# A change to a kernel

A Trainium2 kernel in raw Bass. Each change is traced through the code before it is run; then its result is given, and at the end why.

## The inputs

From the reference program:

~~~python
D_MODEL = 1024
BATCH = 1
SEQ = 1024
DEPTH = 1
PLE_DIM = 256
D_MIX = D_MODEL
GDN_HEADS = 4
GDN_DK = 128
GDN_DV = 128
GDN_QK_W = GDN_HEADS * GDN_DK
GDN_V_W = GDN_HEADS * GDN_DV
GDN_CONV = 4
GDN_CHUNK = 64
CONF_CH = D_MIX - GDN_V_W
CONF_WIDTH = 31
N_GROUPS = 8
EXPERTS_PER_GROUP = 8
N_EXPERTS = N_GROUPS * EXPERTS_PER_GROUP
TOP_K = 2
D_EXPERT = 256
MOE_BLOCK = 128
EPS = 1e-6
IN_COLS = 2 * GDN_QK_W + 2 * GDN_V_W + 2 * GDN_HEADS + 2 * CONF_CH
kernel_name = 'hybrid_gdn_conformer_hmoe_block'
_drawn_inputs = setup_inputs
def setup_inputs(seed: int = 0) -> dict:
    key = jax.random.key(seed)
    ks = jax.random.split(key, 24)
    f32 = jnp.float32
    def nrm(k, shape, scale):
        return jax.random.normal(k, shape, f32) * scale
    def gain(k, shape):
        return 1.0 + 0.05 * jax.random.normal(k, shape, f32)
    dt = jnp.exp(jax.random.uniform(ks[5], (DEPTH, GDN_HEADS), f32, np.log(1e-3), np.log(1e-1)))
    return {
        'x': nrm(ks[0], (BATCH, SEQ, D_MODEL), 1.0),
        'p': nrm(ks[1], (DEPTH, BATCH, SEQ, PLE_DIM), 1.0),
        'g_mix': gain(ks[2], (DEPTH, D_MODEL)),
        'w_in': nrm(ks[3], (DEPTH, D_MODEL, IN_COLS), D_MODEL ** -0.5),
        'w_conv_qkv': nrm(ks[4], (DEPTH, GDN_CONV, 2 * GDN_QK_W + GDN_V_W), GDN_CONV ** -0.5),
        'a_log': jnp.log(jax.random.uniform(ks[6], (DEPTH, GDN_HEADS), f32, 1.0, 16.0)),
        'dt_bias': dt + jnp.log(-jnp.expm1(-dt)),
        'g_gdn_out': gain(ks[7], (DEPTH, GDN_DV)),
        'b_glu': nrm(ks[8], (DEPTH, 2 * CONF_CH), 0.02),
        'w_conv_dw': nrm(ks[9], (DEPTH, CONF_WIDTH, CONF_CH), CONF_WIDTH ** -0.5),
        'b_conv_dw': nrm(ks[10], (DEPTH, CONF_CH), 0.02),
        'ln_conv_g': gain(ks[11], (DEPTH, CONF_CH)),
        'ln_conv_b': nrm(ks[12], (DEPTH, CONF_CH), 0.02),
        'w_out': nrm(ks[13], (DEPTH, D_MIX, D_MODEL), D_MIX ** -0.5),
        'g_moe': gain(ks[14], (DEPTH, D_MODEL)),
        'w_group_router': nrm(ks[15], (DEPTH, D_MODEL, N_GROUPS), D_MODEL ** -0.5),
        'w_expert_router': nrm(ks[16], (DEPTH, D_MODEL, N_EXPERTS), D_MODEL ** -0.5),
        'w_up': nrm(ks[17], (DEPTH, N_EXPERTS, D_MODEL, 2 * D_EXPERT), D_MODEL ** -0.5),
        'w_down': nrm(ks[18], (DEPTH, N_EXPERTS, D_EXPERT, D_MODEL), D_EXPERT ** -0.5),
        'g_ple': gain(ks[19], (DEPTH, D_MODEL)),
        'w_ple_gate': nrm(ks[20], (DEPTH, D_MODEL, D_MODEL), D_MODEL ** -0.5),
        'w_ple_proj': nrm(ks[21], (DEPTH, PLE_DIM, D_MODEL), PLE_DIM ** -0.5),
        'g_final': gain(ks[22], (D_MODEL,)),
    }
def setup_inputs(seed=0):
    import zlib
    import numpy as np
    out = dict(_drawn_inputs(seed))
    spreads = {}
    factors = {'b_glu': 3.714, 'ln_conv_b': 4.496, 'g_ple': 6.908}
    for name, (base, spread) in spreads.items():
        noise = np.random.default_rng([zlib.crc32(name.encode()), seed]).standard_normal(out[name].shape)
        drawn = base * np.exp(spread * noise) if base else spread * noise
        out[name] = __import__('jax').numpy.asarray(drawn.astype(out[name].dtype))
    for name, factor in factors.items():
        out[name] = (out[name] * factor).astype(out[name].dtype)
    return out
~~~

## The kernel

This version passes the check below. Parts that the changes do not touch are left out, as marked.

~~~python
from contextlib import ExitStack
import concourse.bass as bass
from concourse import mybir
P = 128
F32 = mybir.dt.float32
F32R = mybir.dt.float32r
F16 = mybir.dt.float16
BF16 = mybir.dt.bfloat16
I32 = mybir.dt.int32
ALU = mybir.AluOpType
ACT = mybir.ActivationFunctionType
AX = mybir.AxisListType
ds = bass.ds
# ... lines 14 to 18 left out
    def __init__(self, sem, names, credit=False):
        self.sem, self.names, self.next = sem, list(names), 0
# ... lines 21 to 28 left out
    def sem_at(self, name, i=0):
        return self.sem, self.base + i * len(self.names) + self.names.index(name) + 1
def hybrid_block_kernel(nc, x, p, g_mix, w_in, w_conv_qkv, a_log, dt_bias, g_gdn_out, b_glu,
                        w_conv_dw, b_conv_dw, ln_conv_g, ln_conv_b, w_out, g_moe, w_group_router,
                        w_expert_router, w_up, w_down, g_ple, w_ple_gate, w_ple_proj, g_final, out):
    T, D = x.shape[1], x.shape[2]
    NT, NJ = T // P, D // P
    H, DK = a_log.shape[1], g_gdn_out.shape[1]
# ... lines 37 to 39 left out
    KC, CF = w_conv_dw.shape[1], w_conv_dw.shape[2]
    NC_ = CF // P
# ... lines 42 to 45 left out
    NE = w_expert_router.shape[2]
    C = 64
    NOV = 2 * T // C
    NPR = NE // 2
    NIP = NPR + NOV + 1
    y_rows = nc.dram_tensor("y_rows", (2 * T, D), F32, kind="Internal").ap()
    top = ExitStack()
    G2 = range(2)
    def sb(name, shape, dt=F32, ctx=None):
        return (ctx or top).enter_context(nc.sbuf_tensor(name, shape, dt))
    def psum(name, shape, dt=F32, ctx=None):
        return (ctx or top).enter_context(nc.psum_tensor(name, shape, dt))
    def sem(name):
        return top.enter_context(nc.semaphore(name))
# ... lines 60 to 63 left out
    def mm3(ps, lhs, rhs, first, last):
        for k, (a, b) in enumerate(((0, 0), (0, 1), (1, 0))):
            ins = nc.tensor.matmul(ps, lhs[a], rhs[b], start=first and k == 0, stop=last and k == 2)
        return ins
    with top:
        ident = sb("ident", [P, P])
        vecT = sb("vecT", [P, 2, P])
# ... lines 71 to 76 stand in the diff
        BS = 8
        ones, tri, negm, blk8 = (sb(n, [P, P], ctx=masks) for n in ("ones", "tri", "negm", "blk8"))
        lev = sb("lev", [P, 3, P], ctx=masks)
        dl8 = sb("dl8", [P, BS], ctx=masks)
        mhalf, phalf = (sb(n, [P, 2 * H], ctx=masks) for n in ("mhalf", "phalf"))
        n1ctx = ExitStack()
        n1 = [sb("n1_hi", [P, NJ, T], F32R, n1ctx), sb("n1_lo", [P, NJ, T], F32R, n1ctx)]
# ... lines 84 to 86 left out
        tables = ExitStack()
        def at_right(name, shape, dt=F32):
            return tables.enter_context(nc.sbuf_tensor(name, shape, dt, side="right"))
        TH = NT * H
        NP2 = NT // 2
        F4 = [P, H, P]
        HF = [slice(0, 512), slice(512, 1024)]
# ... lines 94 to 98 left out
        ss, rs, mh = (at_right(n, [P, NT]) for n in ("ss", "rs", "mh"))
        wbraw = at_right("wbraw", [P, NJ, 2 * H])
        wba = at_right("wba", [P, NJ, 4 * H], F32R)
        taps_only = ExitStack()
        def for_taps(name, shape, dt=F32):
            return taps_only.enter_context(nc.sbuf_tensor(name, shape, dt, side="right"))
        upad = for_taps("upad", [P, KC - 1 + T])
        gate, odd = for_taps("gate", [P, T]), for_taps("odd", [P, T])
        cin = [for_taps(f"cin{c}", [P, KQ - 1 + T]) for c in "qkv"]
# ... lines 108 to 113 stand in the diff
        R0 = KQ * NQ
        BGLU = lambda m: vecT[:, 1, R0 + m:R0 + m + 1]
        BDW = lambda m: vecT[:, 1, R0 + 2 * NC_ + m:R0 + 2 * NC_ + m + 1]
        LNG = lambda m: vecT[:, 1, ds(R0 + 3 * NC_ + m, 1)]
        LNB = lambda m: vecT[:, 1, ds(R0 + 4 * NC_ + m, 1)]
        GOUT = vecT[:, 1, R0 + 5 * NC_:R0 + 5 * NC_ + 1]
        RV = R0 + 5 * NC_ + 1
# ... lines 121 to 140 left out
        a_sq, a_hi, a_wh, a_drain = (sem("act_" + n) for n in ("sq", "hi", "wh", "drain"))
        v_xn, v_lo, v_low, v_u, v_tap, v_conv = (sem("dve_" + n) for n in ("xn", "lo", "low", "u", "tap", "conv"))
        p_T = sem("pe_T")
        g_steps = Steps(sem("pool_steps"), [f"{n}{t}" for t in range(NT) for n in ("ms", "rs")] + [f"GT{t}" for t in range(NT)])
# ... lines 145 to 150 left out
        a_one = Steps(sem("act_one"), both("silk", "kt", "sqk", "silq", "silv", "sqq", "y8"))
# ... lines 152 to 154 left out
        with ExitStack() as c1:
            xs = qkvT[:, 0:NT, :]
            junk = zT[:, 0, :]
            xn = [zT[:, 1 + s, :] for s in range(2)]
            gB = zT[:, 3, :]
# ... lines 160 to 190 left out
            def _(act):
# ... lines 192 to 216 left out
                def drain(b):
                    i, ps = num[b], ps_b[bank(b)]
# ... lines 219 to 294 left out
            def _(pool):
                done = 0
# ... lines 297 to 438 left out
                    dve.wait_ge(*v_steps.sem_at("sp"))
# ... lines 440 to 525 left out
            def _(pe):
# ... lines 527 to 543 left out
                def part(b, h, js):
                    w, ps = wslot(b), ps_b[bank(b)]
# ... lines 546 to 559 left out
                def strength(n):
                    t, k = divmod(n, 2 * NJ)
                    tok = slice(t * P, (t + 1) * P)
# ... lines 563 to 571 left out
                def mixed_block(b):
# ... lines 573 to 575 left out
                    w, ps = wslot(b), ps_b[bank(b)]
# ... lines 577 to 630 left out
                part(NB - 1, 0, last_js)
                sums(6)
                sums(7)
# ... lines 634 to 639 stand in the diff
        NWO = 4
        s_wo = s_x[0:NWO]
        wo_raw = [qkvT[:, NT + s, :] for s in range(NWO)]
        p_one = Steps(sem("pe_one"), both("tk", "tq", "tv"))
        p_prod = Steps(sem("pe_prod"), both("KK", "QK"))
        p_lr = Steps(sem("pe_lr"), ["LR"] + both("Y8"))
        p_two = Steps(sem("pe_two"), both("U3", "X3", "Y3", "U4", "X4", "Y4", "U5", "X5", "Y5", "U6", "Y6")
                      + [f"{n}{g}" for g in G2 for n in ("kS", "AR", "dS", "o")])
        p_ty = Steps(sem("pe_ty"), both("ty"))
        a_two = Steps(sem("act_two"), both("U3", "U4", "U5", "U6", "Y6") + ["zs0", "zs1"]
                      + [f"va{g}" for g in G2] + both("sqo"))
        elim = [f"{n}{m}" for m in range(BS - 1, 0, -1) for n in ("et", "ex")]
        v_one = Steps(sem("dve_one"), ["ms", "rc", "bk"])
# ... lines 653 to 657 left out
        g_one = Steps(sem("pool_one"), both("d8") + ["sk"] + both("dt", "m3") + ["kg0", "x80", "x81", "kg1"] + both("m4", "qd"))
        g_two = Steps(sem("pool_two"), both("m5") + both("Sg") + [f"{n}{g}" for g in G2 for n in ("mo", "ro")])
        n_sq, n_rs = sem("norm_sq"), sem("norm_rs")
        p_nrm = Steps(sem("pe_nrm"), ["sum0", "var0"] + [f"{n}{i - k}" for i in range(1, NP2) for n, k in (("sum", 0), ("row", 1), ("var", 0))] + [f"row{NP2 - 1}"])
        v_nrm = Steps(sem("dve_nrm"), ["sa0", "sb0", "dev0", "qa0", "qb0", "dg0", "sv0", "ms0"] + [f"{n}{i - k}" for i in range(1, NP2) for n, k in (("sa", 0), ("sb", 0), ("nrm", 1), ("dev", 0), ("qa", 0), ("qb", 0), ("dg", 0), ("sv", 0), ("ms", 0))] + [f"nrm{NP2 - 1}"])
        with ExitStack() as c4:
# ... lines 664 to 666 left out
            ssk, ssq, msk, rck, brk, skr, eqs, sos, mos, ros = (sb("tok_" + n, [P, NT, H], ctx=c4)
                                                               for n in ("ssk", "ssq", "ms", "rc", "bk", "sk", "eq", "so", "mo", "ro"))
            kt, vb, QKT = ([two(f"{n}{s}") for s in G2] for n in ("kt", "vb", "QKT"))
            LT, d8, kg, X, Y, U = (two(n) for n in ("LT", "d8", "kg", "X", "Y", "U"))
            on = d8
            ml = [two(f"ml{s}") for s in G2]
# ... lines 673 to 686 left out
            A = [[psum(f"ps_ga{g}{n}", F4, ctx=c4) for n in G2] for g in G2]
            lent = [A[1][n][:].rearrange("p h c -> p (h c)") for n in G2]
            n_mean, n_var = lent[0][:, 0:2 * P], lent[1][:, 0:2 * P]
            n_rows = [lent[i == NP2 - 1][:, 2 * P:4 * P] for i in range(NP2)]
            Bk = [psum(f"ps_gb{n}", F4, ctx=c4) for n in range(4)]
            LRF = A[0][1][:].rearrange("p h c -> p (h c)")[:, 0:sum(EN)]
# ... lines 693 to 697 left out
            blk = c4.enter_context(nc.Block())
            def query_bank(i, g):
                return Bk[2 + g] if i else A[1][g]
            def tile_of(i, g):
                return 2 * i + g
            def rows(i, g):
                t = 2 * i + g
                return slice(H * t, H * t + H)
            def tok(i, g):
                t = 2 * i + g
                return slice(t * P, (t + 1) * P)
            def heads_of(i, g, n):
                part = slice(H * n, H * (n + 1))
                return qkvs[g][:, part, :] if i else qkvT[:, part, tok(0, g)]
            def columns(i):
                return slice(2 * P * i, 2 * P * (i + 1))
            def pair_cols(t, i):
                return t[:, 2 * i:2 * i + 2, :]
# ... lines 716 to 723 stand in the diff
                    n = "qkv".index(c)
                    for g in G2:
                        if i:
                            act.wait_ge(*(p_one.sem_at(f"tv{g}", i - 1) if c == "v" else p_prod.sem_at(f"QK{g}", i - 1)))
                            if c != "v":
                                act.wait_ge(*g_one.sem_at(f"{'kg' if c == 'k' else 'qd'}{g}", i - 1))
                        nc.scalar.activation(heads_of(i, g, n), qkvT[:, H * n:H * (n + 1), tok(i, g)],
                                             ACT.Silu).then_inc(*a_one(f"sil{c}{g}"))
                def keys(i):
                    for g in G2:
                        act.wait_ge(*p_one.sem_at(f"tk{g}", i))
                        if i >= 2:
                            act.wait_ge(*p_two.sem_at(f"dS{g}", i - 2))
                        nc.scalar.activation(kt[i % 2][g][:], Bk[g][:], ACT.Copy).then_inc(*a_one(f"kt{g}"))
                def squares(i, c):
                    for g in G2:
                        act.wait_ge(*p_one.sem_at(f"t{c}{g}", i))
                        if c == "k":
                            act.wait_ge(*a_one.sem_at(f"kt{g}", i))
# ... lines 743 to 746 left out
                        last.then_inc(*a_one(f"sq{c}{g}"))
                def blocks(i):
                    for g in G2:
                        act.wait_ge(*p_lr.sem_at(f"Y8{g}", i))
                        if i:
                            act.wait_ge(*p_two.sem_at(f"AR{g}", i - 1))
                        nc.scalar.activation(Y[g][:], A[g][0][:], ACT.Copy).then_inc(*a_one(f"y8{g}"))
                def kept(i, l):
                    for g in G2:
                        act.wait_ge(*p_two.sem_at(f"U{l}{g}", i))
                        if l == 3 and i:
                            act.wait_ge(*a_two.sem_at(f"sqo{g}", i - 1))
                        if l < 6:
                            for c in CK:
                                last = nc.scalar.activation(U[g][c, :, c], A[g][1][c, :, c], ACT.Copy)
                            last.then_inc(*a_two(f"U{l}{g}"))
                        else:
                            nc.scalar.activation(U[g][CK[1], :, CK[0]], A[g][0][CK[1], :, CK[1]], ACT.Copy).then_inc(*a_two(f"U{l}{g}"))
                def corner(i):
                    for g in G2:
                        act.wait_ge(*p_two.sem_at(f"Y6{g}", i))
                        nc.scalar.activation(Y[g][CK[0], :, CK[1]], A[g][1][CK[0], :, CK[0]], ACT.Copy, scale=-1.0).then_inc(*a_two(f"Y6{g}"))
                def gates(i):
                    for g in G2:
                        nc.scalar.activation(zT[:, :, tok(i, g)], zT[:, :, tok(i, g)], ACT.Silu).then_inc(*a_two(f"zs{g}"))
                def channel_squares(i):
                    act.wait_ge(*v_nrm.sem_at(f"dev{i}"))
                    if i:
                        act.wait_ge(*p_nrm.sem_at(f"row{i - 1}"))
                    nc.scalar.activation(sqn[:], convT[:, :, columns(i)], ACT.Square, scale=float(CF) ** -0.5).then_inc(n_sq, 1)
                def channels_out(i):
                    act.wait_ge(*v_nrm.sem_at(f"nrm{i}"))
                    for m in range(NC_):
                        nc.scalar.activation(convT[:, m, columns(i)], convT[:, m, columns(i)], ACT.Silu, scale=LNG(m), bias=LNB(m))
                def solved(i, g):
                    act.wait_ge(*v_two.sem_at(f"ve{g}", i))
                    if g:
                        act.wait_ge(*p_two.sem_at("o0", i))
                    elif i:
                        act.wait_ge(*p_two.sem_at("o1", i - 1))
                    nc.scalar.activation(va[:], Bk[1][:], ACT.Copy).then_inc(*a_two(f"va{g}"))
                def out_squares(i, g):
                    act.wait_ge(*p_two.sem_at(f"o{g}", i))
                    for h in range(H):
# ... lines 791 to 812 stand in the diff
                turned(0, "v")
                squares(0, "q")
                blocks(0)
                for i in range(NP2):
                    ahead = i + 1 < NP2
                    levels(i, ahead)
                    solved(i, 0)
# ... lines 820 to 831 stand in the diff
                    for g in G2:
                        if i:
                            pool.wait_ge(*v_cor.sem_at(f"cr{g}", i - 1))
                        if i >= 2:
                            pool.wait_ge(*p_ty.sem_at(f"ty{g}", i - 2))
                        nc.gpsimd.tensor_tensor(d8[g][:], dti[:, rows(i, g), :], blk8[:].unsqueeze(1).to_broadcast(F4), ALU.mult).then_inc(*g_one(f"d8{g}"))
                    pool.wait_ge(*v_one.sem_at("ms", i))
                    nc.gpsimd.tensor_tensor(pair_cols(skr, i), pair_cols(msk, i), phalf[:].rearrange("p (t h) -> p t h", t=2), ALU.pow).then_inc(*g_one("sk"))
                    pool.wait_ge(*v_one.sem_at("bk", i))
                    for g in G2:
                        tab = dti[:, rows(i, g), :]
                        pool.wait_ge(*g_one.sem_at(f"d8{g}", i))
                        nc.gpsimd.tensor_tensor(tab, tab, brk[:, tile_of(i, g), :].unsqueeze(2).to_broadcast(F4), ALU.mult).then_inc(*g_one(f"dt{g}"))
                def level(i, l, g, to, done):
                    nc.gpsimd.tensor_tensor(to[:], LT[g][:], lev[:, l - 3:l - 2, :].to_broadcast(F4), ALU.mult).then_inc(*done)
                def first_level(i):
                    for g in G2:
                        pool.wait_ge(*v_el.sem_at(f"lt{g}", i))
                        if i:
                            pool.wait_ge(*p_two.sem_at(f"U5{g}", i - 1))
                        level(i, 3, g, ml[0][g], g_one(f"m3{g}"))
                def second_level(i):
                    for g in G2:
                        level(i, 4, g, ml[1][g], g_one(f"m4{g}"))
                def block(i, g):
                    pool.wait_ge(*v_el.sem_at("ex1", i))
                    if i:
                        pool.wait_ge(*p_two.sem_at(f"U6{g}", i - 1))
                    wide = [P, H, NBK, BS]
                    nc.gpsimd.tensor_tensor(X[g][:].rearrange("p h (b c) -> p h b c", c=BS),
                                            X8[:, H * g:H * (g + 1), :].unsqueeze(2).to_broadcast(wide),
                                            blk8[:].rearrange("p (b c) -> p b c", c=BS).unsqueeze(1).to_broadcast(wide),
                                            ALU.mult).then_inc(*g_one(f"x8{g}"))
                def read_in(i, g):
                    if i:
                        pool.wait_ge(*p_two.sem_at(f"kS{g}", i - 1))
                    pool.wait_ge(*a_one.sem_at(f"silk{g}", i))
                    nc.gpsimd.tensor_tensor(kg[g][:], heads_of(i, g, 1), egt[:, rows(i, g), :], ALU.mult).then_inc(*g_one(f"kg{g}"))
                def last_level(i):
                    for g in G2:
                        pool.wait_ge(*p_two.sem_at(f"U3{g}", i))
# ... lines 873 to 904 left out
                for i in range(NP2):
                    ahead = i + 1 < NP2
# ... lines 907 to 928 left out
            def _(dve):
# ... lines 930 to 936 left out
                    nc.vector.tensor_scalar(pair_cols(msk, i), pair_cols(ssk, i), EPS, None, ALU.add).then_inc(*v_one("ms"))
                    dve.wait_ge(*v_one.sem_at("ms", i))
# ... lines 939 to 1022 left out
                def half_squares(i):
                    dve.wait_ge(n_sq, i + 1)
# ... lines 1025 to 1028 left out
                def mean_squares(i):
# ... lines 1030 to 1036 left out
                    nc.vector.tensor_scalar(vt, vt, EPS, None, ALU.add).then_inc(*v_nrm(f"ms{i}"))
                def norm_columns(i):
                    dve.wait_ge(*p_nrm.sem_at(f"row{i}"))
                    c = convT[:, :, columns(i)]
                    nc.vector.tensor_tensor(c, c, over_channels(n_rows[i]), ALU.mult).then_inc(*v_nrm(f"nrm{i}"))
                def remainder(i, g):
                    dve.wait_ge(*p_two.sem_at(f"kS{g}", i))
                    if g:
                        dve.wait_ge(*p_two.sem_at("AR0", i))
                    elif i:
                        dve.wait_ge(*p_two.sem_at("AR1", i - 1))
                    nc.vector.tensor_tensor(R[:], vb[i % 2][g][:], Bk[0][:], ALU.subtract).then_inc(*v_two(f"R{g}"))
                def solved(i, g):
                    dve.wait_ge(*p_two.sem_at(f"AR{g}", i))
                    if g:
                        dve.wait_ge(*p_two.sem_at("dS0", i))
                    elif i:
                        dve.wait_ge(*p_two.sem_at("dS1", i - 1))
                    nc.vector.tensor_tensor(ve[:], Bk[1][:], dti[:, rows(i, g), P - 1:P].to_broadcast(F4), ALU.mult).then_inc(*v_two(f"ve{g}"))
                def state(i, g):
                    dve.wait_ge(*p_two.sem_at(f"dS{g}", i))
                    dve.wait_ge(*g_two.sem_at(f"Sg{g}", i))
                    if g:
                        dve.wait_ge(*p_two.sem_at("o0", i))
                    elif i:
                        dve.wait_ge(*p_two.sem_at("o1", i - 1))
                    nc.vector.tensor_tensor(S[1 - g][:], Sg[:], Bk[0][:], ALU.add).then_inc(*v_two(f"S{g}"))
                def outputs(i):
                    for g in G2:
                        dve.wait_ge(*g_two.sem_at(f"ro{g}", i))
# ... lines 1067 to 1086 stand in the diff
                        corners(i + 1)
                        corner_table(i + 1)
                        query_products(i + 1)
                        key_products(i + 1)
# ... lines 1091 to 1098 left out
                query_products(0)
                for i in range(NP2):
                    ahead = i + 1 < NP2
                    levels(i, ahead)
# ... lines 1103 to 1108 stand in the diff
                    if i:
                        norm_columns(i - 1)
                    state(i, 0)
                    if ahead:
# ... lines 1113 to 1115 left out
                    if ahead:
                        eliminate(i + 1, (3,))
                    half_squares(i)
                    solved(i, 1)
                    if ahead:
                        eliminate(i + 1, (2, 1))
# ... lines 1122 to 1128 stand in the diff
                def heads(f):
                    for h in range(H):
                        last = f(h)
# ... lines 1132 to 1139 left out
                def turn(i, c, g):
                    n = "qkv".index(c)
                    pe.wait_ge(*a_one.sem_at(f"sil{c}{g}", i))
                    if c == "v":
                        pe.wait_ge(*a_one.sem_at(f"kt{g}", i))
                        pe.wait_ge(*a_one.sem_at(f"sqk{g}", i))
# ... lines 1146 to 1152 left out
                def products(i, c, g):
                    q, k = heads_of(i, g, 0), heads_of(i, g, 1)
                    if c == "KK":
                        pe.wait_ge(*(a_one.sem_at(f"sqq{g}", i) if i else a_one.sem_at(f"silk{g}", 0)))
                        heads(lambda h: mm(Bk[2 + g][:, h], k[:, h], k[:, h])).then_inc(*p_prod(f"KK{g}"))
                    else:
                        pe.wait_ge(*v_val.sem_at(f"vb{g}", i))
                        heads(lambda h: mm(Bk[g][:, h], k[:, h], q[:, h])).then_inc(*p_prod(f"QK{g}"))
                def spread(i):
                    pe.wait_ge(*v_el.sem_at("ee", i))
                    if i:
                        pe.wait_ge(*a_two.sem_at("Y60", i - 1))
                    mm(LRF, blk8[:], E8[:]).then_inc(*p_lr("LR"))
                def blocks(i):
                    for g in G2:
                        pe.wait_ge(*g_one.sem_at(f"x8{g}", i))
                        if g and i == 0:
                            pe.wait_ge(*a_one.sem_at("sqq1", 0))
                        if g and i:
                            pe.wait_ge(*v_nrm.sem_at(f"dev{i - 1}"))
                        heads(lambda h: nc.tensor.transpose(A[g][0][:, h], X[g][:, h], ident[:])).then_inc(*p_lr(f"Y8{g}"))
# ... lines 1174 to 1215 left out
                        pe.wait_ge(*a_two.sem_at("Y60", i))
# ... lines 1217 to 1256 left out
                def levels(i, ahead):
# ... lines 1258 to 1273 left out
                    if ahead:
# ... lines 1275 to 1281 left out
                    if ahead:
# ... lines 1283 to 1286 left out
                    if ahead:
# ... lines 1288 to 1293 left out
                    if ahead:
# ... lines 1295 to 1297 left out
                    level_u(i, 6, 1)
                    if ahead:
                        products(n, "QK", 0)
# ... lines 1301 to 1306 stand in the diff
                for g in G2:
                    products(0, "KK", g)
                spread(0)
# ... lines 1310 to 1313 left out
                for i in range(NP2):
                    ahead = i + 1 < NP2
                    levels(i, ahead)
                    read_state(i, 0)
# ... lines 1318 to 1330 stand in the diff
                    if ahead:
# ... lines 1332 to 1346 stand in the diff
        gates = sb("gates", [P, NT, 2], ctx=route)
        mh1 = sb("mh1", [P, 1], ctx=route)
        eps1 = sb("eps1", [P, 1], ctx=route)
# ... lines 1350 to 1357 left out
        def last_pair(t):
            return isinstance(t, int) and t >= NT - 2
        def early(t, n):
# ... lines 1361 to 1373 stand in the diff
        p_all = qkvT[:, NT + 2:NT + 4, :].rearrange("p a (t d) -> p (a t) d", d=PD)
# ... lines 1375 to 1402 stand in the diff
                    if last_pair(t):
# ... lines 1404 to 1421 stand in the diff
                    tok = ds(t * P, P)
                    nc.scalar.activation(mix[g][0][:, 0:H, :], zT[:, :, tok], ACT.Copy)
                    nc.scalar.activation(mix[g][0][:, H:NJ, :], convT[:, :, tok], ACT.Copy).then_inc(o_mh, 1)
                def channels(t):
                    act.wait_ge(o_T, t + 1)
                    if not early(t, 1):
# ... lines 1428 to 1439 stand in the diff
                        act.wait_ge(o_sq, t)
                    wait_alone(act, o_h1, t + 1)
                    nc.scalar.activation(junk5[:].unsqueeze(1), tile(t), ACT.Square, scale=float(D) ** -0.5, accum_out=s1[g][:]).then_inc(o_sq, 1)
# ... lines 1443 to 1445 left out
            def _(pool):
                nc.gpsimd.memset(wr[:, :, NR:NRP], 0.0).then_inc(s_set, 1)
                nc.gpsimd.memset(mh1[:], -0.5).then_inc(s_set, 1)
                nc.gpsimd.memset(eps1[:], EPS).then_inc(s_set, 1)
                pool.wait_ge(s_set, 3)
                def step(t, g, i, last):
                    pool.wait_ge(o_sq, t + 1)
                    nc.gpsimd.tensor_tensor(s1[g][:], s1[g][:], eps1[:], ALU.add).then_inc(o_ms, 1)
                    pool.wait_ge(o_ms, t + 1)
                    nc.gpsimd.tensor_tensor(r1[g][:], s1[g][:], mh1[:], ALU.pow).then_inc(o_rs, 1)
                over_tiles(pool, step)
            @blk.vector
            def _(dve):
                def mix_low(t, g):
                    dve.wait_ge(o_mh, t + 1)
                    tok = ds(t * P, P)
                    nc.vector.tensor_tensor(mix[g][1][:, 0:H, :], zT[:, :, tok], mix[g][0][:, 0:H, :].bitcast(F32), ALU.subtract)
                    nc.vector.tensor_tensor(mix[g][1][:, H:NJ, :], convT[:, :, tok], mix[g][0][:, H:NJ, :].bitcast(F32),
                                            ALU.subtract).then_inc(o_ml, 1)
# ... lines 1465 to 1481 stand in the diff
                    residual(1)
                    if not early(t, 1):
                        keep_logits(t - 1)
                    if not early(t, 2):
# ... lines 1486 to 1492 stand in the diff
            @blk.tensor
            def _(pe):
# ... lines 1495 to 1512 stand in the diff
                        pe.wait_ge(o_xT, t)
                    for j in range(NJ):
                        last = nc.tensor.transpose(ps_T[:, j, :], xn2[g][:, j * P:(j + 1) * P], ident[:])
                    last.then_inc(o_T, 1)
                def routers(t):
                    pe.wait_ge(o_xT, t + 1)
                    if early(t, 1):
                        pe.wait_ge(s_wr, 32)
                    else:
                        pe.wait_ge(o_lg, t)
                    for j in range(NJ):
# ... lines 1524 to 1533 stand in the diff
                    routers(t - 1)
# ... lines 1535 to 1540 stand in the diff
        nov = sb("nov", [1, 1], I32, route)
        eov = sb("eov", [1, NOV], I32, route)
        NS = 2
        NJF = FE // P
        s_up = [sem(f"s_up{k}") for k in range(NS)]
        s_dn = [sem(f"s_dn{k}") for k in range(NS)]
        edge = ExitStack()
        def at_edge(name, shape, dt=F32):
            return edge.enter_context(nc.sbuf_tensor(name, shape, dt, side="right"))
        xg = [at_edge(f"xg{k}", [P, D]) for k in range(NS)]
        xg_x = at_edge("xg_x", [C, D])
# ... lines 1552 to 1554 left out
        def gather(to, count, index):
            nc.gpsimd.indirect_dma_start(to, None, xn_rows, bass.IndirectOffsetOnAxis(index, 0),
                                         bounds_check=T - 1, oob_is_err=False).then_inc(count, 16)
        wring = ExitStack()
        wup = [[sb(f"wup{k}{c}", [P, NJ, 2 * FE], ctx=wring) for c in G2] for k in range(NS)]
        wdn = [[t[:, c * NJF:(c + 1) * NJF, :] for c in G2] for t in (zT, convT)]
# ... lines 1561 to 1567 left out
        e_T, e_pT, e_pp, e_out = (sem("ple_" + n) for n in ("T", "pT", "pp", "out"))
        s_ppe, s_pps, s_ppl = sem("s_ppe"), sem("s_pps"), sem("s_ppl")
        W8 = [P, NT, NG]
        with ExitStack() as c6:
# ... lines 1572 to 1613 left out
            def _(dve):
                done = 0
# ... lines 1616 to 1701 left out
                wo_ = [1, NOV, NE]
# ... lines 1703 to 1810 left out
            return {j: [sb(f"wg{j}_{n}", [P, D], F32R, wgs) for n in ("hi", "lo")] for j in range(first_, last_)}
# ... lines 1812 to 1861 left out
        with ExitStack() as c7:
# ... lines 1863 to 1958 left out
            def _(pool):
# ... lines 1960 to 2001 left out
                def root(t, n):
                    ms, rs = (f_msa, f_msb)[n], (f_rsa, f_rsb)[n]
# ... lines 2004 to 2099 left out
            def _(dve):
# ... lines 2101 to 2165 left out
                def scale(t):
# ... lines 2167 to 2342 left out
~~~

## The check

Each version is built for the chip and then run in the instruction-level simulator with its race detector on. The run must end, and the outputs must be finite and agree with the reference within bounds. A version can fail by a data race, a semaphore race, a deadlock, NaN or inf, wrong values, a read of memory that it has not written, or a refusal by the build. The simulator fills memory that was never written with NaN and refuses most reads of bytes that still belong to an earlier tile.

## Change 1, to the kernel above

~~~diff
--- before.py
+++ after.py
@@ -71,6 +71,10 @@
         ba = sb("ba", [P, NT, 2 * H])
         proj = ExitStack()
         convT = sb("convT", [P, NC_, T], ctx=proj)
+        out_first = ExitStack()
+        sb("mixf_skip", [P, H, T], ctx=out_first)
+        mixf = [[sb(f"mixf_{n}{g}", [P, NJ, P], F32R, out_first) for n in ("hi", "lo")] for g in (1, 0)][::-1]
+        out_first.close()
         qkvT = sb("qkvT", [P, NQ, T], ctx=proj)
         zT = sb("zT", [P, H, T], ctx=proj)
         masks = ExitStack()
@@ -108,6 +112,12 @@
         for n, t in (("wh2", wh), ("wl2", wl)):
             t.append(for_taps(n, [P, NJ, P], F32R)[:])
         taps_only.close()
+        wo_there = ExitStack()
+        wo_right = []
+        for c in range(2):
+            wo_there.enter_context(nc.sbuf_tensor(f"wo_skip{c}", [P, D], F32, side="right"))
+            wo_right += [wo_there.enter_context(nc.sbuf_tensor(f"wo_right{c}{n}", [P, D], F32R, side="right")) for n in range(3)]
+        wo_there.close()
         dti, egt = at_right("dti", [P, TH, P]), at_right("egt", [P, TH, P])
         DW = lambda k, m: vecT[:, 0, k * NC_ + m:k * NC_ + m + 1]
         CQ = lambda k, m: vecT[:, 1, k * NQ + m:k * NQ + m + 1]
@@ -634,6 +644,31 @@
                 part(NB - 1, 1, every)
         n1ctx.close()
         gdn = ExitStack()
+        def wo_places(ctx, name, between):
+            def row(n):
+                return sb(f"{name}{n}", [P, D], F32R, ctx)
+            h3, l3, h4 = row("h3"), row("l3"), row("h4")
+            between(0)
+            l4 = row("l4")
+            between(1)
+            h5 = row("h5")
+            between(2)
+            l5 = row("l5")
+            between(3)
+            h7 = row("h7")
+            between(4)
+            l7 = row("l7")
+            between(5)
+            h6, l6 = row("h6"), row("l6")
+            return [[wo_right[j] for j in (5, 4, 3)] + [h3, h4, h5, h6, h7], [wo_right[j] for j in (2, 1, 0)] + [l3, l4, l5, l6, l7]]
+        gap_bytes = (10 * NT * H * 4, 4 * P * H * 2, 4 * P * H * 2, 4 * P * H * 2, 4 * P * H * 4, 4 * P * H * 4)
+        wo_early = ExitStack()
+        wo4 = wo_places(wo_early, "wo4_", lambda n: sb(f"wo4_skip{n}", [P, gap_bytes[n] // 4], ctx=wo_early))
+        wo_early.close()
+        o_mh, o_ml, o_o0, o_o1 = (sem("out_" + n) for n in ("mh", "ml", "o0", "o1"))
+        s_wo_hi, s_wo_lo = sem("s_wo_hi"), sem("s_wo_lo")
+        s_xr = [sem(f"s_xr{g}") for g in G2]
+        hres = qkvT[:, 0:NT, :]
         NBK = P // BS
         CK = [slice(0, P // 2), slice(P // 2, P)]
         LV = (3, 4, 5)
@@ -716,8 +751,13 @@
             @blk.sync
             def _(sp):
                 sp.wait_ge(*a_one.sem_at("silv1", NP2 - 1))
-                for j in range(NWO):
-                    sp.dma_start(wo_raw[j], w_out[0, j * P:(j + 1) * P, :]).then_inc(s_wo[j], 16)
+                for j in range(NJ):
+                    if j >= NWO:
+                        sp.wait_ge(s_wo_lo, j - NWO + 1)
+                    sp.dma_start(wo_raw[j % NWO], w_out[0, j * P:(j + 1) * P, :]).then_inc(s_wo[j % NWO], 16)
+                    if j == NWO:
+                        for g in G2:
+                            sp.dma_start(hres[:, g, :], x[0, g * P:(g + 1) * P, :]).then_inc(s_xr[g], 16)
             @blk.scalar
             def _(act):
                 def turned(i, c):
@@ -791,22 +831,45 @@
                         last = nc.scalar.activation(U[g][:, h], Bk[2 + g][:, h], ACT.Square, scale=float(DK) ** -0.5,
                                                     accum_out=sos[:, tile_of(i, g), h:h + 1])
                     last.then_inc(*a_two(f"sqo{g}"))
+                def mix_high(t):
+                    nc.scalar.activation(mixf[t][0][:, 0:H, :], zT[:, :, tok(0, t)], ACT.Copy)
+                    nc.scalar.activation(mixf[t][0][:, H:NJ, :], convT[:, :, tok(0, t)], ACT.Copy).then_inc(o_mh, 1)
+                def wo_high(j):
+                    act.wait_ge(s_wo[j % NWO], 16 * (j // NWO + 2))
+                    nc.scalar.activation(wo4[0][j][:], wo_raw[j % NWO], ACT.Copy).then_inc(s_wo_hi, 1)
                 def levels(i, ahead):
                     kept(i, 3)
                     if ahead:
                         turned(i + 1, "k")
                         keys(i + 1)
                         squares(i + 1, "k")
+                    else:
+                        act.wait_ge(*a_one.sem_at("silv1", i))
+                        mix_high(0)
+                        for j in range(3):
+                            wo_high(j)
                     kept(i, 4)
                     if ahead:
                         turned(i + 1, "q")
                         turned(i + 1, "v")
+                    else:
+                        mix_high(1)
+                        for g in G2:
+                            act.wait_ge(*g_one.sem_at(f"qd{g}", i))
+                            act.wait_ge(*g_one.sem_at(f"kg{g}", i))
+                            act.wait_ge(*p_prod.sem_at(f"QK{g}", i))
+                        wo_high(3)
                     kept(i, 5)
                     if ahead:
                         squares(i + 1, "q")
+                    else:
+                        wo_high(4)
                     kept(i, 6)
                     corner(i)
                     gates(i)
+                    if not ahead:
+                        wo_high(5)
+                        wo_high(6)
                 keys(0)
                 squares(0, "k")
                 turned(0, "q")
@@ -820,12 +883,13 @@
                     if i:
                         channels_out(i - 1)
                     channel_squares(i)
+                    if not ahead:
+                        wo_high(7)
                     solved(i, 1)
                     out_squares(i, 0)
                     out_squares(i, 1)
                     if ahead:
                         blocks(i + 1)
-                channels_out(NP2 - 1)
             @blk.gpsimd
             def _(pool):
                 def scaled(i):
@@ -1067,20 +1131,39 @@
                         if i:
                             dve.wait_ge(*p_ty.sem_at(f"ty{g}", i - 1))
                         nc.vector.tensor_tensor(on[g][:], Bk[2 + g][:], bc(ros[:, tile_of(i, g), :]), ALU.mult).then_inc(*v_two(f"on{g}"))
+                        if i == NP2 - 1 and g == 0:
+                            mix_low(1)
+                            wo_low(6)
                     for g in G2:
                         dve.wait_ge(*p_ty.sem_at(f"ty{g}", i))
                         dve.wait_ge(*a_two.sem_at(f"zs{g}", i))
                         nc.vector.scalar_tensor_tensor(zT[:, :, tok(i, g)], Bk[g][:], GOUT, zT[:, :, tok(i, g)], ALU.mult, ALU.mult).then_inc(*v_two(f"y{g}"))
+                def mix_low(t):
+                    dve.wait_ge(o_mh, t + 1)
+                    nc.vector.tensor_tensor(mixf[t][1][:, 0:H, :], zT[:, :, tok(0, t)], mixf[t][0][:, 0:H, :].bitcast(F32), ALU.subtract)
+                    nc.vector.tensor_tensor(mixf[t][1][:, H:NJ, :], convT[:, :, tok(0, t)], mixf[t][0][:, H:NJ, :].bitcast(F32),
+                                            ALU.subtract).then_inc(o_ml, 1)
+                def wo_low(j):
+                    dve.wait_ge(s_wo_hi, j + 1)
+                    nc.vector.tensor_tensor(wo4[1][j][:], wo_raw[j % NWO], wo4[0][j][:].bitcast(F32), ALU.subtract).then_inc(s_wo_lo, 1)
                 def levels(i, ahead):
                     level(i, 3)
                     half_sums(i)
                     if ahead:
                         norms(i + 1)
+                    else:
+                        dve.wait_ge(*p_two.sem_at("o1", i - 1))
+                        wo_low(0)
+                        wo_low(1)
                     level(i, 4)
                     whole_sums(i)
                     if ahead:
                         values(i + 1)
+                    else:
+                        wo_low(2)
                     level(i, 5)
+                    if not ahead:
+                        mix_low(0)
                     if ahead:
                         query_norms(i + 1)
                         start_blocks(i + 1)
@@ -1103,6 +1186,9 @@
                     remainder(i, 0)
                     if ahead:
                         eliminate(i + 1, (7, 6))
+                    else:
+                        wo_low(3)
+                        wo_low(4)
                     solved(i, 0)
                     if ahead:
                         eliminate(i + 1, (5,))
@@ -1122,7 +1208,11 @@
                     whole_squares(i)
                     state(i, 1)
                     mean_squares(i)
+                    if not ahead:
+                        wo_low(5)
                     outputs(i)
+                    if not ahead:
+                        wo_low(7)
                 norm_columns(NP2 - 1)
             @blk.tensor
             def _(pe):
@@ -1301,6 +1391,18 @@
                         products(n, "QK", 1)
                     level_y(i, 6, 0)
                     level_y(i, 6, 1)
+                def out_first(*parts):
+                    for j, h in parts:
+                        pe.wait_ge(o_ml, 1)
+                        pe.wait_ge(s_wo_lo, j + 1)
+                        if j == 0:
+                            pe.wait_ge(*a_two.sem_at("Y60", NP2 - 1))
+                            pe.wait_ge(*a_two.sem_at("U60", NP2 - 1))
+                        ps = A[0][h][:].rearrange("p h c -> p (h c)")
+                        last = mm3(ps, [mixf[0][0][:, j, :], mixf[0][1][:, j, :]],
+                                   [wo4[0][j][:, 512 * h:512 * (h + 1)], wo4[1][j][:, 512 * h:512 * (h + 1)]], j == 0, j == NJ - 1)
+                        if j == NJ - 1:
+                            last.then_inc((o_o0, o_o1)[h], 1)
                 pe.wait_ge(s_zero, 1)
                 for g in G2:
                     turn(0, "k", g)
@@ -1318,13 +1420,19 @@
                     if ahead:
                         spread(i + 1)
                     channel_sums(i)
+                    if not ahead:
+                        out_first((0, 0))
                     solve(i, 0)
                     if i:
                         channel_rows(i - 1)
                     change(i, 0)
                     read_out(i, 0)
                     read_state(i, 1)
+                    if not ahead:
+                        out_first((0, 1))
                     solve(i, 1)
+                    if not ahead:
+                        out_first((1, 0), (1, 1))
                     change(i, 1)
                     channel_squares(i)
                     read_out(i, 1)
@@ -1332,15 +1440,15 @@
                         blocks(i + 1)
                     if not ahead:
                         turn_out(i, 0)
+                        out_first((2, 0), (2, 1), (3, 0), (3, 1))
                         turn_out(i, 1)
                         channel_rows(i)
+                        out_first(*[(j, h) for j in range(4, NJ) for h in G2])
         gdn.close()
-        tables.close()
         masks.close()
         NG = w_group_router.shape[2]
         NR = NG + NE
         FE = w_down.shape[2]
-        hres = qkvT[:, 0:NT, :]
         xn_rows = nc.dram_tensor("xn_rows", (T, D), F32, kind="Internal").ap()
         route = ExitStack()
         logits = sb("logits", [P, NT, NR], ctx=route)
@@ -1361,13 +1469,12 @@
             return isinstance(t, int) and t < n
         def tile(t):
             return hres[:, ds(t, 1), :] if not isinstance(t, int) else hres[:, t:t + 1, :]
-        o_mh, o_ml, o_o0, o_o1, o_h0, o_h1, o_sq, o_ms, o_rs = (sem("out_" + n) for n in ("mh", "ml", "o0", "o1", "h0", "h1", "sq", "ms", "rs"))
+        o_h0, o_h1, o_sq, o_ms, o_rs = (sem("out_" + n) for n in ("h0", "h1", "sq", "ms", "rs"))
         o_xn, o_T, o_xT, o_r, o_lg = (sem("out_" + n) for n in ("xn", "T", "xT", "r", "lg"))
-        s_wo_hi, s_wo_lo = sem("s_wo_hi"), sem("s_wo_lo")
         s_wr, s_set, s_gb = sem("s_wr"), sem("s_set"), s_x[NWO + 2]
-        s_xr = [sem(f"s_xr{g}") for g in G2]
         s_xn = [sem(f"s_xn{g}") for g in G2]
         NRP = 96
+        WO_PAD = 1264
         PD = p.shape[3]
         NJP = PD // P
         pp_rows = nc.dram_tensor("pp_rows", (T, D), F32, kind="Internal").ap()
@@ -1375,28 +1482,32 @@
         wpp = qkvT[:, NT:NT + 2, :]
         s_pin = sem("s_pin")
         with ExitStack() as c5:
-            wo = [sb(f"wo_{n}", [P, NJ, D], F32R, c5) for n in ("hi", "lo")]
-            mix = [[sb(f"mix_{n}{g}", [P, NJ, P], F32R, c5) for n in ("hi", "lo")] for g in G2]
-            xr = [sb(f"xr{g}", [P, D], ctx=c5) for g in G2]
-            xn2 = [sb(f"xn2{g}", [P, D], ctx=c5) for g in G2]
-            xT = sb("xT", [P, NJ, P], ctx=c5)
+            s1 = [sb(f"s1{g}", [P, 1], ctx=c5) for g in G2]
+            r1 = [sb(f"r1{g}", [P, 1], ctx=c5) for g in G2]
+            sb("wo_pad", [P, WO_PAD // 4], ctx=c5)
+            here = {}
+            def between(n):
+                if n == 0:
+                    sb("wo_gap", [P, gap_bytes[0] // 4], ctx=c5)
+                for name in ((), ("mh0",), ("ml0",), ("mh1",), ("ml1", "xn0"), ("xn1", "xT"))[n]:
+                    here[name] = sb(f"out_{name}", [P, NJ, P], F32R if name[0] == "m" else F32, c5)
+            wo = wo_places(c5, "wo_", between)
+            mix = [[here[f"m{n}{g}"] for n in "hl"] for g in G2]
+            xn2 = [here[f"xn{g}"][:].rearrange("p j c -> p (j c)") for g in G2]
+            xT = here["xT"]
             gB = sb("gB", [P, D], ctx=c5)
             wr = sb("wr", [P, NJ, NRP], ctx=c5)
             junk5 = sb("junk5", [P, D], BF16, c5)
-            s1 = [sb(f"s1{g}", [P, 1], ctx=c5) for g in G2]
-            r1 = [sb(f"r1{g}", [P, 1], ctx=c5) for g in G2]
             ps_o = psum("ps_o", [P, 2, 512], ctx=c5)
             ps_T = psum("ps_T", [P, NJ, P], ctx=c5)
             ps_r = psum("ps_r", [P, 512], ctx=c5)
             blk = c5.enter_context(nc.Block())
             @blk.sync
             def _(sp):
-                for j in range(NWO, NJ):
-                    sp.wait_ge(s_wo_lo, j - NWO + 1)
-                    sp.dma_start(wo_raw[j % NWO], w_out[0, j * P:(j + 1) * P, :]).then_inc(s_wo[j % NWO], 16)
-                for g in G2:
-                    sp.dma_start(xr[g][:], x[0, g * P:(g + 1) * P, :]).then_inc(s_xr[g], 16)
-                sp.wait_ge(s_wo_lo, NJ)
+                sp.dma_start(gB[:], g_moe.partition_broadcast(P)).then_inc(s_gb, 16)
+                sp.wait_ge(s_set, 1)
+                sp.dma_start(wr[:, :, 0:NG], w_group_router[0].rearrange("(j p) n -> p j n", p=P)).then_inc(s_wr, 16)
+                sp.dma_start(wr[:, :, NG:NR], w_expert_router[0].rearrange("(j p) n -> p j n", p=P)).then_inc(s_wr, 16)
                 sp.dma_start(p_all, p[0, 0].rearrange("(t q) d -> q t d", q=P)).then_inc(s_pin, 16)
                 sp.dma_start(wpp, w_ple_proj[0].rearrange("(j q) n -> q j n", q=P)).then_inc(s_pin, 16)
                 def step(t, g, i, last):
@@ -1404,18 +1515,14 @@
                         sp.wait_ge(o_xn, t + 1)
                     else:
                         wait_alone(sp, o_h1, t + 1)
-                        sp.dma_start(xr[g][:], x[0, ds((t + 2) * P, P), :]).then_inc(s_xr[g], 16)
+                        sp.dma_start(tile(t + 2), x[0, ds((t + 2) * P, P), :].unsqueeze(1)).then_inc(s_xr[g], 16)
                         wait_alone(sp, o_xn, t + 1)
-                    sp.dma_start(xn_rows[ds(t * P, P), :], xn2[g][:]).then_inc(s_xn[g], 16)
+                    sp.dma_start(xn_rows[ds(t * P, P), :], xn2[g]).then_inc(s_xn[g], 16)
                 over_tiles(sp, step)
                 for g in G2:
                     sp.wait_ge(s_xn[g], 16 * NT // 2)
             @blk.scalar
             def _(act):
-                act.dma_start(gB[:], g_moe.partition_broadcast(P)).then_inc(s_gb, 16)
-                act.wait_ge(s_set, 1)
-                act.dma_start(wr[:, :, 0:NG], w_group_router[0].rearrange("(j p) n -> p j n", p=P)).then_inc(s_wr, 16)
-                act.dma_start(wr[:, :, NG:NR], w_expert_router[0].rearrange("(j p) n -> p j n", p=P)).then_inc(s_wr, 16)
                 def mix_high(t, g):
                     if not early(t, 2):
                         wait_alone(act, o_o1, t - 1)
@@ -1428,12 +1535,13 @@
                         act.wait_ge(o_r, t)
                     nc.scalar.activation(xT[:, 0:4, :], ps_T[:, 0:4, :], ACT.Copy)
                     nc.scalar.activation(xT[:, 4:8, :], ps_T[:, 4:8, :], ACT.Copy).then_inc(o_xT, 1)
-                mix_high(0, 0)
-                for j in range(NJ):
-                    act.wait_ge(s_wo[j % NWO], 16 * (j // NWO + 2))
-                    nc.scalar.activation(wo[0][:, j, :], wo_raw[j % NWO], ACT.Copy).then_inc(s_wo_hi, 1)
+                for m in range(NC_):
+                    c = convT[:, m, slice(T - 2 * P, T)]
+                    done = nc.scalar.activation(c, c, ACT.Silu, scale=LNG(m), bias=LNB(m))
+                done.then_inc(n_sq, 1)
+                act.wait_ge(n_sq, NP2 + 1)
                 def step(t, g, i, last):
-                    if not last:
+                    if not last and not early(t, 1):
                         mix_high(t + 1, 1 - g)
                     if not early(t, 1):
                         channels(t - 1)
@@ -1465,17 +1573,13 @@
                 def keep_logits(t):
                     dve.wait_ge(o_r, t + 1)
                     nc.vector.tensor_copy(logits[:, ds(t, 1), :], ps_r[:, 0:NR].unsqueeze(1)).then_inc(o_lg, 1)
-                mix_low(0, 0)
-                for j in range(NJ):
-                    dve.wait_ge(s_wo_hi, j + 1)
-                    nc.vector.tensor_tensor(wo[1][:, j, :], wo_raw[j % NWO], wo[0][:, j, :].bitcast(F32), ALU.subtract).then_inc(s_wo_lo, 1)
                 dve.wait_ge(s_gb, 16 + 16)
                 def step(t, g, i, last):
                     def residual(h):
                         dve.wait_ge((o_o0, o_o1)[h], t + 1)
-                        nc.vector.tensor_tensor(hres[:, ds(t, 1), HF[h]], ps_o[:, h:h + 1, :], xr[g][:, HF[h]].unsqueeze(1),
+                        nc.vector.tensor_tensor(hres[:, ds(t, 1), HF[h]], ps_o[:, h:h + 1, :], hres[:, ds(t, 1), HF[h]],
                                                 ALU.add).then_inc((o_h0, o_h1)[h], 1)
-                    if not last:
+                    if not last and not early(t, 1):
                         mix_low(t + 1, 1 - g)
                     dve.wait_ge(s_xr[g], 16 + 16 * i)
                     residual(0)
@@ -1486,7 +1590,7 @@
                         dve.wait_ge(o_T, t - 1)
                         dve.wait_ge(s_xn[g], 16 * i)
                     dve.wait_ge(o_rs, t + 1)
-                    nc.vector.scalar_tensor_tensor(xn2[g][:].unsqueeze(1), tile(t), r1[g][:], gB[:].unsqueeze(1),
+                    nc.vector.scalar_tensor_tensor(xn2[g].unsqueeze(1), tile(t), r1[g][:], gB[:].unsqueeze(1),
                                                    ALU.mult, ALU.mult).then_inc(o_xn, 1)
                 over_tiles(dve, step)
                 keep_logits(NT - 1)
@@ -1495,18 +1599,11 @@
                 def out_half(t, g, h):
                     if not early(t, 1):
                         pe.wait_ge((o_h0, o_h1)[h], t)
+                    m = mixf[1] if early(t, 2) else mix[g]
                     for j in range(NJ):
-                        last = mm3(ps_o[:, h, :], [mix[g][0][:, j, :], mix[g][1][:, j, :]],
-                                   [wo[0][:, j, HF[h]], wo[1][:, j, HF[h]]], j == 0, j == NJ - 1)
+                        last = mm3(ps_o[:, h, :], [m[0][:, j, :], m[1][:, j, :]],
+                                   [wo[0][j][:, HF[h]], wo[1][j][:, HF[h]]], j == 0, j == NJ - 1)
                     last.then_inc((o_o0, o_o1)[h], 1)
-                def out_both():
-                    for j in range(NJ):
-                        pe.wait_ge(s_wo_lo, j + 1)
-                        for h in range(2):
-                            last = mm3(ps_o[:, h, :], [mix[0][0][:, j, :], mix[0][1][:, j, :]],
-                                       [wo[0][:, j, HF[h]], wo[1][:, j, HF[h]]], j == 0, j == NJ - 1)
-                            if j == NJ - 1:
-                                last.then_inc((o_o0, o_o1)[h], 1)
                 def transposes(t, g):
                     pe.wait_ge(o_xn, t + 1)
                     if not early(t, 1):
@@ -1524,10 +1621,9 @@
                         last = nc.tensor.matmul(ps_r[:, 0:NRP], xT[:, j, :], wr[:, j, :], start=j == 0, stop=j == NJ - 1)
                     last.then_inc(o_r, 1)
                 def step(t, g, i, last):
+                    if early(t, 1):
+                        return
                     pe.wait_ge(o_ml, t + 1)
-                    if early(t, 1):
-                        out_both()
-                        return
                     out_half(t, g, 0)
                     transposes(t - 1, 1 - g)
                     out_half(t, g, 1)
@@ -1535,6 +1631,7 @@
                 over_tiles(pe, step)
                 transposes(NT - 1, 1)
                 routers(NT - 1)
+        tables.close()
         MX = (T - 1) // C
         gidx = sb("gidx", [P, NIP], I32, route)
         sidx = sb("sidx", [P, NIP], I32, route)
~~~

### Trace

1. Hunks in order.
   - `mixf`: four [P, NJ, P] F32R tiles (4 KiB each) after a 16 KiB skip, at qkvT's future address.
   - `wo_right`: six 4 KiB rows plus two skips, at the future address of `dti`/`egt`.
   - `wo_places`, `gap_bytes`, `wo4`: ten rows over the pair-loop buffers. Semaphores and `hres` move up.
   - SP, first block: all eight `w_out` loads, plus x tiles 0 and 1 into `hres`.
   - ACT: `mix_high`, `wo_high` in the last pair; last `channels_out` moved out.
   - Pool: only context lines.
   - DVE: `mix_low`, `wo_low` in the last pair.
   - PE: `out_first` accumulates tile 0 in `A[0][0]`, `A[0][1]`.
   - `tables.close()` goes after the output block.
   - Output block: `wo`, `mix`, `xn2`, `xT` re-placed; gB/wr loads on SP; `xr` replaced by `hres`; tile 0 products gone.

2. Where does `mixf` land? The skip is H·T·4 = 16 KiB, so it starts at qkvT row 4. With `for g in (1, 0)`, hi1, lo1, hi0, lo0 are rows 4, 5, 6, 7; `[::-1]` makes `mixf[1]` rows 4-5 and `mixf[0]` rows 6-7, the raw k heads. `wo_raw` is rows 8-11 (v) and `hres` rows 0-7. `mix_high(0)` runs in pair 3 after `act.wait_ge(*a_one.sem_at("silv1", i))`, so every raw k has been read by the Silu. Pair 0 uses k in place, but `turned(1, ...)` waits for QK and kg of pair 0. Closed.

3. x loads to `hres[:, 0:2]` overwrite raw q rows 0 and 1. SP waited `silv1` of pair 3; silq comes earlier on ACT, and pair 0's in-place q is covered by the QK and qd waits in `turned(1, "q")`. Closed.

4. Are tiles 0 and 1 of zT and convT final when `mix_high` reads them? y0/y1 of pair 0 precede `ve0` of pair 1 on DVE, which ACT waits for. `channels_out(0)` has no increment, but ACT then issues `channel_squares(1)` with n_sq. DVE consumes n_sq and later DVE steps come back to ACT. The Trainium skill gives ACT as strict FIFO. Ordered long before pair 3.

5. `wo_right`: `dti` is 32 rows of 512 B, right-aligned. Allocating downward, skip0 covers rows 24-31, pair 3. `wo_right[0..2]` are pairs 2, 1, 0 of dti; `[3..5]` the same for egt. hi0-2 take egt pairs 0, 1, 2; lo0-2 take dti pairs 0, 1, 2. Pair 3 still uses only its own rows. dti of pair 2 is last read by DVE's `solved(2, 1)`, and DVE writes lo2. For egt of pair 2, kg and qd are waited in `turned(3, ...)`. Whether Pool's Sg step also reads egt, and where it stands against `m3` of pair 3, lies in lines left out; nothing printed shows a clash.

6. `wo4` against the pair buffers. h3, l3, h4 make 12 KiB; lines 664 to 666 are left out, but two [P, 12, P] `qkvs` make exactly 2·6 KiB. The skip of 10·8·4·4 = 1280 B matches ten `tok_` tables. Then l4 = kt0, skip kt1, h5 = vb0, skip vb1, l5 = QKT0, skip QKT1, h7 = LT, skip d8 and kg, l7 = X, skip Y and U, h6 = ml0, l6 = ml1. Pair 3 has parity 1, so kt0, vb0 and QKT0 are spent after pair 2.
   - h3: `wo_high(3)` waits qd, kg and QK of pair 3 for both g. QK follows vb, which follows the turned v. The qd and QK waits are those `turned(i + 1, "q")` has at the same place, and the kg wait is one that `turned(i + 1, "k")` has earlier, so they introduce no new cycle.
   - h6: after `kept(i, 5)` (U5) and `corner`. h7 and l7: after U6; Pool's `block` itself reuses X on U6 alone. Closed.

7. Semaphore counts. s_x gives 16 at entry; load j gives 32 for j < 4 and 48 for j ≥ 4, equal to `16 * (j // NWO + 2)`. Each reload waits `s_wo_lo` ≥ j-3. DVE's order is 0,1 / 2 / 3,4 / 5 / 6 / 7, increasing.

8. Deadlock? ACT after kept 3: mix_high(0), wo_high 0-2, needing only loads. DVE after level 3: wo_low 0,1 need those; wo_low(2) follows. ACT after kept 5: wo_high(4) needs wo_low(0), already passed on DVE. After gates: wo_high 5, 6 need wo_low 1, 2. wo_high(7) needs wo_low(3), which DVE does after `remainder(3, 0)`, needing kS0 from PE. PE reaches `out_first((0, 0))` after `read_state(3, 0)`, needing o_ml ≥ 1, and mix_low(0) precedes remainder. `out_first` with j = 2, 3 needs s_wo_lo ≥ 4, early. The j = 4..7 group comes after both `turn_out` calls and `channel_rows`, while wo_low(7) needs only ty1 and wo_high(7). wo_low(6), between on0 and on1, needs wo_high(6), which needs s_wo_lo ≥ 3. No cycle.

9. PSUM. `out_first` opens `A[0][h]` after Y60 and U60. Later users of A in pair 3 are `lent` = `A[1]`; `spread` and `blocks` into `A[0]` need `ahead`. Each half is alone in its 512-fp32 bank, so the first matmul's clearing of the bank (the Trainium skill's PSUM page) harms no other group. `mm3` starts only at j = 0 and stops at j = 7; operands are F32R as before. `A` is the first printed PSUM allocation of its block and `ps_o` of the next, so `ps_o[:, h]` is the bank of `A[0][h]`. DVE reads it on o_o0/o_o1 ≥ 1.

10. Does `wo` meet `wo4`? masks held 4·512 + 1536 + 32 + 32 + 32 = 3680 B. Now logits 2304, gates 64, pad 1264 make 3632, leaving 48 B for six [P, 1] tiles: mh1, eps1, s1×2, r1×2, equal at 8 B each. The constant fits that rounding; lines 1350 to 1357 are left out. `between` fills 1280, 4096, 4096, 4096, 8192, 8192, equal to `gap_bytes`. So wo reads the rows written earlier, and `mix`, `xn`, `xT` fall in the gaps. `wo_right` stays alive because `tables` closes only after this block.

11. Space in the output block: left about 80 KiB of big tensors, 2 KiB small, 3.6 KiB, 69.25 KiB rows and gaps, 9 KiB gB/wr/junk5, near 164 KiB; right about 33 KiB plus hidden small tables. That is well under 208 KiB.

12. Output loop. o_mh = o_ml = 2 at entry; t = 0 skips, and mix_high(2) makes 3, which mix_low(2) waits for. Tile 1 uses `mixf[1]`; x for tiles 4 and 5 overwrites it only after o_h1 ≥ 3, after PE's tile 1. `mixf[0]` died in the previous block, so tiles 6 and 7 are free. s_xr is 16 from the previous block and `16 + 16 * i` after; DVE waits before the in-place add.

13. The last Silu: n_sq is 4, then 5, and `act.wait_ge(n_sq, NP2 + 1)` covers it before tiles 6 and 7 are mixed. gB and wr loads keep s_gb, s_wr and the s_set wait. SP's removed `s_wo_lo` ≥ NJ wait guarded `p_all` and `wpp` over `wo_raw`; wo_low(7) now lies in the previous block. `xn2` is now an AP, and every use drops `[:]` or slices it. The tensor name `out_xT` equals a semaphore's name; the Trainium skill does not say they share names.

14. Nothing printed fails. The riskiest access is wo read through new allocations at old addresses; 3632 + 48 = 3680 and the matching gaps close it. Residual doubt is the hidden Pool order around egt of pair 2 and the hidden allocations. The forecast is a pass.

Verdict before the run: it passes the check (chance of passing: 77 in 100).

### Result

The version read memory that it had not written, or went out of bounds.

~~~text
RuntimeError: Attempt to read data for psum tensor ps_o (id: 13) accessed memory that's potentially conflicting with
  - ps_ga00 (line 57, 
~~~

## Trying a fix

The message says that a read named `ps_o` touched PSUM bytes that belong to `ps_ga00`, which is `A[0][0]`; its reason is cut after "line 57". `out_first` accumulates tile 0 into `A[0][h]`. The new PE `step` returns at t = 0, so nothing writes `ps_o` before DVE's `residual(0)` waits for `o_o0` ≥ 1 and reads `ps_o[:, h:h + 1, :]`. Equal addresses do not make one tensor. The repair has to read tile 0 under the name that wrote it, for both halves, and leave `ps_o` to later tiles. `wo` repeats the slip: its rows outside `wo_right` are new tensors, but `wo4` received the writes. The `wo_places` call stays here for its spacing, while reads go through `wo4`.

~~~diff
--- before.py
+++ after.py
@@ -1492,5 +1492,6 @@
                 for name in ((), ("mh0",), ("ml0",), ("mh1",), ("ml1", "xn0"), ("xn1", "xT"))[n]:
                     here[name] = sb(f"out_{name}", [P, NJ, P], F32R if name[0] == "m" else F32, c5)
-            wo = wo_places(c5, "wo_", between)
+            wo_places(c5, "wo_", between)
+            wo = wo4
             mix = [[here[f"m{n}{g}"] for n in "hl"] for g in G2]
             xn2 = [here[f"xn{g}"][:].rearrange("p j c -> p (j c)") for g in G2]
@@ -1578,5 +1579,6 @@
                     def residual(h):
                         dve.wait_ge((o_o0, o_o1)[h], t + 1)
-                        nc.vector.tensor_tensor(hres[:, ds(t, 1), HF[h]], ps_o[:, h:h + 1, :], hres[:, ds(t, 1), HF[h]],
+                        ps = A[0][h][:].rearrange("p h c -> p (h c)").unsqueeze(1) if early(t, 1) else ps_o[:, h:h + 1, :]
+                        nc.vector.tensor_tensor(hres[:, ds(t, 1), HF[h]], ps, hres[:, ds(t, 1), HF[h]],
                                                 ALU.add).then_inc((o_h0, o_h1)[h], 1)
                     if not last and not early(t, 1):
~~~

Tile 0 is read from the tensors that hold its sums, in the same [P, 1, 512] shape, and tile 1 starts `ps_o` only after `o_h0` or `o_h1`. `wo4` is likewise read by its writer's name. No count or space total changes. The risk is that the output block's allocations do not match the gaps around `wo4`, which rests on left-out lines, or that a later fault was hidden. A pass is likely. Chance of passing: 77 in 100.

The patched version failed with a data race.

~~~text
RaceCondition: Single-core race (core 0)
WRITE(out_mh0) without proper synchronization with prior op READ(wo4_h5) which is PE instruction #2427, but this WRITE is only synchronized with PE instructions through #2411.
Prior Instruction I-5740 :  PE Matmult out=[dt.float32@ps_o_set:[[1024, 128], [1, 512]]] in=[dt.float32r@wo4_h5_set:[[1024, 128], [1, 512]], dt.float32r@mixf_hi1_set+640:[[1024, 128], [1, 128]]] start_tensor_calc=False stop_tensor_calc=False tile_size=(128, 128) tile_position=(0, 0) 
Current Instruction I-5429 : ACT Activation out=[dt.float32r@out_mh0_set+512:[[1024, 128], [1, 512]]] in=[dt.float32@convT_set+256:[[4096, 128], [1024, 4], [1, 128]], 0, 1, 0] func=ActivationFunctionType.Copy  update:S[out_mh]++1
~~~

### A second try, on top of the first

The first fault is gone: tile 0's read passed, and PE now reads `wo4_h5` for `ps_o`. Another fault, hidden until then, shows. ACT's write of `out_mh0` from float 512 on, `mix_high`'s second half, is ordered only after PE #2411, while #2427 still reads `wo4_h5`. `h5` comes one 4096-byte gap after `l4`, and `out_mh0` is as long, so equal bases could not overlap. The write to the first half drew no complaint, so the output layout likely sits a little higher. `WO_PAD` does not restore the old base, whether by size rounding or by left-out lines. A guessed constant would be fragile. The buffers between the rows must instead be placed in the same allocation as `wo4`; the output block then only needs one span to reserve the area.

~~~diff
--- before.py
+++ after.py
@@ -664,5 +664,11 @@
         gap_bytes = (10 * NT * H * 4, 4 * P * H * 2, 4 * P * H * 2, 4 * P * H * 2, 4 * P * H * 4, 4 * P * H * 4)
         wo_early = ExitStack()
-        wo4 = wo_places(wo_early, "wo4_", lambda n: sb(f"wo4_skip{n}", [P, gap_bytes[n] // 4], ctx=wo_early))
+        wo_here = {}
+        def wo_between(n):
+            if n == 0:
+                sb("wo4_skip0", [P, gap_bytes[0] // 4], ctx=wo_early)
+            for name in ((), ("mh0",), ("ml0",), ("mh1",), ("ml1", "xn0"), ("xn1", "xT"))[n]:
+                wo_here[name] = sb(f"wo4_{name}", [P, NJ, P], F32R if name[0] == "m" else F32, wo_early)
+        wo4 = wo_places(wo_early, "wo4_", wo_between)
         wo_early.close()
         o_mh, o_ml, o_o0, o_o1 = (sem("out_" + n) for n in ("mh", "ml", "o0", "o1"))
@@ -1486,15 +1492,9 @@
             r1 = [sb(f"r1{g}", [P, 1], ctx=c5) for g in G2]
             sb("wo_pad", [P, WO_PAD // 4], ctx=c5)
-            here = {}
-            def between(n):
-                if n == 0:
-                    sb("wo_gap", [P, gap_bytes[0] // 4], ctx=c5)
-                for name in ((), ("mh0",), ("ml0",), ("mh1",), ("ml1", "xn0"), ("xn1", "xT"))[n]:
-                    here[name] = sb(f"out_{name}", [P, NJ, P], F32R if name[0] == "m" else F32, c5)
-            wo_places(c5, "wo_", between)
+            sb("wo_span", [P, 10 * D + sum(gap_bytes) // 4], ctx=c5)
             wo = wo4
-            mix = [[here[f"m{n}{g}"] for n in "hl"] for g in G2]
-            xn2 = [here[f"xn{g}"][:].rearrange("p j c -> p (j c)") for g in G2]
-            xT = here["xT"]
+            mix = [[wo_here[f"m{n}{g}"] for n in "hl"] for g in G2]
+            xn2 = [wo_here[f"xn{g}"][:].rearrange("p j c -> p (j c)") for g in G2]
+            xT = wo_here["xT"]
             gB = sb("gB", [P, D], ctx=c5)
             wr = sb("wr", [P, NJ, NRP], ctx=c5)
~~~

`mix`, `xn2` and `xT` now share one base with `wo4`, so no shift can make them meet its rows. `wo_span` holds ten 4096-byte rows and 29952 bytes of gaps, 70912 bytes, as before, so the space total is unchanged and `gB` stays above the rows. What remains is the smaller tiles below the span, whose exact ends rest on left-out lines, and a later hidden fault. The balance favours a pass. Chance of passing: 77 in 100.

The patched version passed the check.

The passing run confirms both tries together; the patched version was not run on a chip. The `ps` edit only reads what are likely the same bytes under their writer's name, so it answers the check and likely changes nothing on a chip; the second try removes a real overlap. No order is added and nothing of the change is given up. No run tested `wo = wo4` alone. "must instead be placed" is too strong: a pad that restores the base would also do. That the tiles around `wo_span` stay clear of the rows rests on left-out lines and on the passing run.

## Why change 1 failed

The deciding rule is in the stated check and the message: most reads, this one among them, must go through the tensor that wrote the bytes. Before the change, `out_both` wrote `ps_o` in the same block that read it. On PSUM the semaphore orders the read and the message puts `ps_o` over `ps_ga00`, so a chip would likely read the right sum.

The second fault is one of placement: buffers that exactly fill the gaps between the rows of an earlier allocation keep clear of those rows only if both layouts start at one address. The size of the shift rests on left-out lines. With slots of 32 bytes, the printed tiles come to 2304 + 64 + 1280 + 6·32 = 3840 against the masks' 3680, so the rows likely lay 160 bytes high. That fits a write whose second half alone met the next row. It would harm a chip too, where a mix tile would overwrite weights still in use. In the change as first made, the `wo` rows outside `wo_right` would be shifted in the same way and would read the wrong bytes, so `wo = wo4` is more than a change of name.

The trace in hindsight. Step 9 went wrong. It noted that "`ps_o[:, h]` is the bank of `A[0][h]`" and closed on the address and the semaphore. Asking which instruction writes those bytes under the name `ps_o` would have shown that none does for tile 0.

Steps 10 and 14 made the same error for `wo`: "So wo reads the rows written earlier". The data was written under `wo4`. `mixf[1]` in the same diff is read under its own name, which marks the contrast.

Step 10 also chose 8 B for each [P, 1] tile because that made 3632 + 48 equal 3680. No printed line gives 8. The race in the first try's run shows that the two layouts did not start at one address. The patched version places the buffers together with the rows, so their fit no longer rests on that sum.

To carry over. When a change carries data across a closed allocation by placing a new tensor at the old address, check for every first read that the same tensor wrote the bytes. Do not derive the slot size from the total it is meant to confirm; where buffers must fit between kept rows, place them in one allocation with the rows, or make sure that both layouts start at the same address.
